# A change to a kernel

A Trainium2 kernel in Tile. Each change is traced through the code before it is run; then its result is given, and at the end why.

## The inputs

From the reference program:

~~~python
D_MODEL = 1024
BATCH = 1
SEQ = 256
DEPTH = 1
EPS = 1e-6
ROPE_THETA = 500000.0
ROPE_FRACTION = 4
ROT_HEAD_DIM = 64
ROPE_DIM = ROT_HEAD_DIM // ROPE_FRACTION
Q_BLOCK = 128
MAX_POS_OFFSET = 2048
DA_HEADS = 4
DA_QK_DIM = 64
DA_V_DIM = 2 * DA_QK_DIM
DA_WIDTH = DA_HEADS * DA_V_DIM
DS_HEADS = 8
DS_KV_HEADS = 2
DS_HEAD_DIM = 64
DS_WIDTH = DS_HEADS * DS_HEAD_DIM
IDX_HEADS = 8
IDX_DIM = 64
TOPK_MAX = 256
MEM_TOKENS = 256
MEM_HEADS = 4
MEM_HEAD_DIM = 128
MEM_WIDTH = MEM_HEADS * MEM_HEAD_DIM
PEER_HEADS = 8
PEER_N_KEYS = 128
PEER_N_EXPERTS = PEER_N_KEYS * PEER_N_KEYS
PEER_QUERY_DIM = 128
PEER_HALF = PEER_QUERY_DIM // 2
PEER_TOPK = 16
PEER_CHUNK = 128
DA_Q_COLS = DA_HEADS * 2 * DA_QK_DIM
DA_K_COLS = DA_HEADS * 2 * DA_QK_DIM
DA_V_COLS = DA_WIDTH
DS_Q_COLS = DS_WIDTH
DS_K_COLS = DS_KV_HEADS * DS_HEAD_DIM
DS_V_COLS = DS_KV_HEADS * DS_HEAD_DIM
IX_Q_COLS = IDX_HEADS * IDX_DIM
IX_K_COLS = IDX_DIM
IX_W_COLS = IDX_HEADS
GATE_COLS = 2 * D_MODEL
def setup_inputs(seed=0):
    out = dict(first_inputs(seed))
    for name, value in second_inputs(seed + 1).items():
        if name != "x":
            out[name + "_2"] = value
    return out
def setup_inputs(seed=0):
    import zlib
    import numpy as np
    out = dict(_drawn_inputs(seed))
    spreads = {}
    factors = {'da_subln_g': 3.205,
     'gate_bias': 5.436,
     'norm_mem_g': 8.0,
     'mem_kv_norm_g': 6.952,
     'norm_ffn_g': 2.803,
     'ffn_conv_b_2': 8.0,
     'ple_gate_norm_2': 5.828,
     'rw_a0_2': 4.268,
     'rw_k_k_2': 3.586,
     'rw_k_a_2': 2.727,
     'rw_ln_w_2': 3.106,
     'rw_ln_b_2': 8.0,
     'mla_q_norm_2': 8.0,
     'mla_kv_norm_2': 4.988}
    for name, (base, spread) in spreads.items():
        noise = np.random.default_rng([zlib.crc32(name.encode()), seed]).standard_normal(out[name].shape)
        drawn = base * np.exp(spread * noise) if base else spread * noise
        out[name] = __import__('jax').numpy.asarray(drawn.astype(out[name].dtype))
    for name, factor in factors.items():
        out[name] = (out[name] * factor).astype(out[name].dtype)
    return out
~~~

## The kernel

This version passes the check below. Parts that the changes do not touch are left out, as marked.

~~~python
import math
from contextlib import ExitStack
import numpy as np
import concourse.bacc as bacc
import concourse.bass as bass
import concourse.tile as tile
from concourse import mybir
from concourse._compat import with_exitstack
from concourse.bass_utils import run_bass_kernel_spmd
from concourse.masks import make_identity
F32 = mybir.dt.float32
F32R = mybir.dt.float32r
I32 = mybir.dt.int32
U32 = mybir.dt.uint32
AF = mybir.ActivationFunctionType
OP = mybir.AluOpType
AX = mybir.AxisListType.X
PSUM = bass.MemoryType.PSUM
S = 256
D = 1024
EPS = 1e-6
NEG = -1e30
BIGNEG = -3e38
TWO_PI = 2.0 * math.pi
C1 = 6.28125
C2 = float(np.float32(np.floor((TWO_PI - C1) * 2.0**21) / 2.0**21))
C3 = float(np.float32(TWO_PI - C1 - C2))
PI_SAFE = 3.1415925
# ... lines 29 to 35 stand in the diff
PROJ_W = [512, 512, 512, 512, 392, 512, 512, 512, 512, 512]
COLS = {}
NCOL = 0
for _n, _w in (
    ("norm_mix", 8), ("norm_mem", 8), ("mem_kv", 8), ("norm_ffn", 8), ("subln", 1),
    ("attn0", 8), ("attn1", 8), ("ffn0", 8), ("ffn1", 8), ("pg0", 8), ("pg1", 8),
    ("q_norm", 3), ("kv_norm", 2),
    ("mu", 12), ("mu_wa", 1), ("mu_g", 2), ("w0", 4), ("a0", 4), ("k_k", 4), ("k_a", 4), ("r_k", 4),
    ("cw0", 66), ("cw1", 66), ("cb0", 22), ("cb1", 22),
):
    COLS[_n] = (NCOL, _w)
    NCOL += _w
def blocks(w, kpc, widths):
    k, n = w.shape
    assert sum(widths) == n and k % (128 * kpc) == 0
    out = []
    o = 0
    for wd in widths:
        for c in range(k // (128 * kpc)):
            b = w[c * kpc * 128:(c + 1) * kpc * 128, o:o + wd]
            out.append(b.reshape(kpc, 128, wd).transpose(1, 0, 2).reshape(-1))
        o += wd
    return np.ascontiguousarray(np.concatenate(out))
def blocks_m(w, mt, mper):
    k, n = w.shape
    nk, nm = k // 128, n // mt
    assert k % 128 == 0 and n % mt == 0 and nm % mper == 0
    b = w.reshape(nk, 128, nm // mper, mper, mt).transpose(2, 1, 3, 0, 4)
    return np.ascontiguousarray(b.reshape(-1))
def percol(v):
    v = np.asarray(v).reshape(-1)
    return v.reshape(-1, 128).T
def pad_col(v, n=128):
    o = np.zeros((n, 1), np.float32)
    o[:len(v), 0] = v
    return o
def pack(i):
    f = {}
    f["x"] = i["x"][0]
    f["mem"] = i["mem"][0]
    f["pos"] = np.ascontiguousarray(np.stack([i["positions"][0], i["positions_2"][0]], 0).reshape(2, 2, 128).transpose(2, 0, 1).reshape(128, 4))
    w = i["w_in"][0]
    dsq = w[:, 1536:2048].reshape(D, 2, 4, 64).transpose(0, 2, 1, 3).reshape(D, 512)
    ixk = w[:, 2816:2880]
    w = np.concatenate([
        w[:, 0:512], w[:, 512:1024], dsq, w[:, 2304:2816],
        w[:, 2048:2176], ixk, ixk, w[:, 2176:2304], w[:, 2880:2888],
        w[:, 1024:1536], w[:, 2888:4936],
    ], 1)
    f["w_in"] = blocks(w, 4, PROJ_W)
    f["w_ba"] = blocks(i["w_branch_a"][0], 4, [512, 512])
    wb = i["w_branch_b"][0].reshape(2, 4, 64, D).transpose(1, 0, 2, 3).reshape(512, D)
    f["w_bb"] = blocks(wb, 4, [512, 512])
    f["w_out"] = blocks(i["w_out"][0], 4, [512, 512])
    f["w_mq"] = blocks_m(i["w_mem_q"][0], 128, 2)
    f["w_mk"] = blocks_m(i["w_mem_kv"][0][:, :512], 128, 2)
    f["w_mv"] = blocks(i["w_mem_kv"][0][:, 512:], 4, [512])
    f["w_mo"] = blocks(i["w_mem_o"][0], 4, [512, 512])
    f["w_pq"] = blocks_m(i["peer_w_q"][0], 128, 2)
    f["subk"] = np.ascontiguousarray(i["peer_sub_keys"][0].transpose(1, 3, 0, 2).reshape(128, 1024))
    f["u"] = np.ascontiguousarray(i["peer_u"][0].reshape(64, 2, 128, 8, 128).transpose(0, 4, 1, 3, 2).reshape(64, 128, 2048))
    f["v"] = np.ascontiguousarray(i["peer_v"][0].reshape(64, 2, 128, 1024).transpose(0, 2, 1, 3).reshape(64, 128, 2048))
    h = i["hyb_w_in_2"][0]
    f["w_hq"] = blocks_m(h[:, 0:1024], 128, 2)
    f["w_hv"] = blocks(h[:, 1024:1536], 4, [512])
    f["w_hr"] = blocks_m(h[:, 1536:3072], 128, 2)
    f["w_hl"] = blocks_m(h[:, 3072:3200], 128, 1)
    f["w_hg"] = blocks_m(h[:, 3200:3360], 80, 2)
# ... lines 104 to 149 left out
def block_kernel(ctx: ExitStack, tc: tile.TileContext, a: dict, out: bass.AP, start=0, stop=99):
    nc = tc.nc
    V, A, G, T = nc.vector, nc.scalar, nc.gpsimd, nc.tensor
    const = ctx.enter_context(tc.tile_pool(name="const", bufs=1))
    wraw = ctx.enter_context(tc.tile_pool(name="wraw", bufs=3))
    whi = ctx.enter_context(tc.tile_pool(name="whi", bufs=5))
    wlo = ctx.enter_context(tc.tile_pool(name="wlo", bufs=5))
    hT = ctx.enter_context(tc.tile_pool(name="hT", bufs=1))
    sm = ctx.enter_context(tc.tile_pool(name="sm", bufs=2))
    pa = ctx.enter_context(tc.tile_pool(name="pa", bufs=4, space=PSUM))
    pp = ctx.enter_context(tc.tile_pool(name="pp", bufs=4, space=PSUM))
    def pool(name, bufs):
        return tc.tile_pool(name=name, bufs=bufs, reuse_waits="tile")
    def acc(name="acc"):
        return pa.tile([128, 512], F32, name=name, tag="acc")
    def bank(name="bank"):
        return pp.tile([128, 512], F32, name=name, tag="bank")
# ... lines 167 to 186 left out
        V.tensor_scalar(out=v, in0=x, scalar1=mul, scalar2=add, op0=OP.mult, op1=OP.add)
        t = sm.tile([128, n], F32, name="rs_t", tag=f"rs_t{n}")
        V.tensor_scalar(out=t.bitcast(I32), in0=v.bitcast(I32), scalar1=1, scalar2=None, op0=OP.logical_shift_right)
        V.tensor_scalar(out=y.bitcast(I32), in0=t.bitcast(I32), scalar1=-1.0, scalar2=1597463007.0, op0=OP.mult, op1=OP.add)
        V.tensor_scalar(out=v, in0=v, scalar1=-0.5, scalar2=None, op0=OP.mult)
# ... lines 192 to 199 left out
    def plan_chunk(name, off, n, size, eng=None, pieces=None):
        for i in pieces if pieces is not None else range(-(-n // size)):
            where[name, off, i] = len(plan)
            plan.append((name, off, n, size, i, eng or V))
    def plan_a(name, kpc, widths, nk):
        off = 0
        for wd in widths:
            for _ in range(nk // kpc):
                plan_chunk(name, off, kpc * wd, (1024 // wd) * wd)
                off += 128 * kpc * wd
    def plan_b(name, nk, nm, mper, mt=128):
        sz = nk * mt
        for m0 in range(0, nm, mper):
            plan_chunk(name, m0 * 128 * sz, mper * sz, (1024 // sz) * sz)
# ... lines 214 to 229 left out
            hi = whi.tile([128, 1024], F32R, name="hi")
# ... lines 231 to 256 left out
        T.matmul(ps, l[0], r[0], start=first, stop=False)
        T.matmul(ps, l[0], r[1], start=False, stop=False)
        T.matmul(ps, l[1], r[0], start=False, stop=last)
    def lin_a(name, kpc, widths, xT, nk, cons):
        get = xT if callable(xT) else (lambda k: (xT[0][:, k, :], xT[1][:, k, :]))
        off = 0
        n0 = 0
        for wd in widths:
# ... lines 265 to 275 left out
            for t in range(2):
                cons(t, n0, wd, ps[t])
            n0 += wd
# ... lines 279 to 290 left out
    def split(ps, hi, lo, scale=None):
# ... lines 292 to 299 left out
        hi = p.tile([128, nk, 256], F32R, name=name + "h", tag=f"Th{nk}")
# ... lines 301 to 329 left out
    def add_resid(t, n0, wd, ps):
        V.tensor_tensor(out=xr[:, t, n0:n0 + wd], in0=xr[:, t, n0:n0 + wd], in1=ps[:, :wd], op=OP.add)
# ... lines 332 to 334 left out
        V.tensor_scalar(out=k, in0=ang, scalar1=1.0 / TWO_PI, scalar2=shift, op0=OP.mult, op1=OP.add)
# ... lines 336 to 339 left out
        V.scalar_tensor_tensor(out=r, in0=k, scalar=-C1, in1=ang, op0=OP.mult, op1=OP.add)
        V.scalar_tensor_tensor(out=r, in0=k, scalar=-C2, in1=r, op0=OP.mult, op1=OP.add)
        V.scalar_tensor_tensor(out=r, in0=k, scalar=-C3, in1=r, op0=OP.mult, op1=OP.add)
        if shift:
            V.tensor_scalar(out=r, in0=r, scalar1=shift * TWO_PI, scalar2=None, op0=OP.add)
        V.tensor_scalar(out=r, in0=r, scalar1=PI_SAFE, scalar2=-PI_SAFE, op0=OP.min, op1=OP.max)
        A.activation(out=dst, in_=r, func=AF.Sin)
# ... lines 347 to 370 left out
        A.activation(out=e_out, in_=sc[:, :nk], func=AF.Exp, scale=-1.0, bias=mx, accum_out=sums)
    def transpose_p(pool, p0, p1, name="pT"):
        ps = bank("pspt")
        T.transpose(ps[:, 0:128], p0, ident)
# ... lines 375 to 377 left out
        A.copy(out=pT, in_=ps[:, :384])
        return pT
    def stage_mix():
        with ExitStack() as es:
            p1 = es.enter_context(tc.tile_pool(name="mx1", bufs=1))
            p2 = es.enter_context(tc.tile_pool(name="mx2", bufs=2))
            p4 = es.enter_context(tc.tile_pool(name="mx4", bufs=3))
# ... lines 385 to 405 left out
            def cons(t, n0, wd, ps):
                ci = n0 // 512 if n0 < 2048 else (4 if n0 == 2048 else 5 + (n0 - 2440) // 512)
                if ci <= 4:
# ... lines 409 to 411 left out
                    A.copy(out=q[:, :nh * 64], in_=ps[:, :nh * 64])
                    if ci == 4:
                        A.copy(out=dsv[:, t, :], in_=ps[:, 256:384])
                        A.copy(out=ixw[:, t, :], in_=ps[:, 384:392])
# ... lines 416 to 428 left out
                elif ci == 5:
                    A.copy(out=dav[:, t, :], in_=ps)
# ... lines 431 to 496 left out
            for j in range(4):
                pso = acc("ob")
                for r in range(2):
                    pv = []
                    for t in range(2):
# ... lines 502 to 505 left out
                        e = p4.tile([128, 256], F32, name="es", tag="em")
                        sums = sm.tile([128, 1], F32, name="dss", tag="dss")
                        causal_softmax(p4, ps[:, :nk], nk, selb[:, t, :nk], 0.125, e[:, :nk], sums)
                        rs = sm.tile([128, 1], F32, name="dsr", tag="dsr")
                        V.reciprocal(out=rs, in_=sums)
                        pn = p4.tile([128, 256], F32, name="pn", tag="at")
                        V.tensor_scalar(out=pn[:, :nk], in0=e[:, :nk], scalar1=rs, scalar2=None, op0=OP.mult)
                        pv.append(pn)
                    pT = transpose_p(p2, pv[0][:, :128], pv[1])
                    o = pso[r * 64:(r + 1) * 64, 0:256]
                    T.matmul(o, dsv[:, 0, r * 64:(r + 1) * 64], pT[:, 0:256], start=True, stop=False)
                    T.matmul(o[:, 128:256], dsv[:, 1, r * 64:(r + 1) * 64], pT[:, 256:384], start=False, stop=True)
                split(pso[:, 0:256], obT[0][:, j, :], obT[1][:, j, :])
            mix = p1.tile([128, 2, D], F32, name="mix", tag="xs")
            def cons_a(t, n0, wd, ps):
                V.tensor_tensor(out=mix[:, t, n0:n0 + wd], in0=sg[:, t, n0:n0 + wd], in1=ps, op=OP.mult)
            def cons_b(t, n0, wd, ps):
                tmp = p4.tile([128, 512], F32, name="mixt", tag="qtok")
                V.tensor_tensor(out=tmp, in0=sg[:, t, D + n0:D + n0 + wd], in1=ps, op=OP.mult)
                G.tensor_tensor(out=mix[:, t, n0:n0 + wd], in0=mix[:, t, n0:n0 + wd], in1=tmp, op=OP.add)
            lin_a("w_ba", 4, [512, 512], oaT, 4, cons_a)
            lin_a("w_bb", 4, [512, 512], obT, 4, cons_b)
            mT = transpose_split(mix, 8, "mT")
            lin_a("w_out", 4, [512, 512], mT, 8, add_resid)
    def stage_mem():
        with ExitStack() as es:
            p1 = es.enter_context(tc.tile_pool(name="me1", bufs=1))
            p2 = es.enter_context(tc.tile_pool(name="me2", bufs=2))
            mem = p1.tile([128, 2, D], F32, name="mem")
            nc.sync.dma_start(mem, a["mem"].rearrange("(t p) d -> p t d", p=128))
            mT = norm_T(mem, "mem_kv", p1, "memT")
            kT = p1.tile([128, 4, 256], F32, name="mkT")
            def cons_k(m0, mc, ps):
                A.copy(out=kT[:, m0:m0 + mc, :].rearrange("p m n -> p (m n)"), in_=ps)
            lin_b("w_mk", 8, 4, 2, mT, cons_k)
            mv = p1.tile([128, 2, 512], F32, name="mv")
            def cons_v(t, n0, wd, ps):
                A.copy(out=mv[:, t, :], in_=ps)
            lin_a("w_mv", 4, [512], mT, 8, cons_v)
            xT = norm_T(xr, "norm_mem", p1, "xmT")
            qT = p1.tile([128, 4, 256], F32, name="mqT")
            def cons_q(m0, mc, ps):
                A.copy(out=qT[:, m0:m0 + mc, :].rearrange("p m n -> p (m n)"), in_=ps)
            lin_b("w_mq", 8, 4, 2, xT, cons_q)
            oT = (p1.tile([128, 4, 256], F32R, name="moTh"), p1.tile([128, 4, 256], F32R, name="moTl"))
            for h in range(4):
                pst = [bank("psmt") for _ in range(1)][0]
                for t in range(2):
                    ps = bank("psm")
                    T.matmul(ps[:, :256], qT[:, h, t * 128:(t + 1) * 128], kT[:, h, :], start=True, stop=True)
                    e = p2.tile([128, 256], F32, name="me", tag="me")
                    sums = sm.tile([128, 1], F32, name="mes", tag="dss")
                    causal_softmax(p2, ps[:, :256], 256, None, 128.0 ** -0.5, e, sums)
                    rs = sm.tile([128, 1], F32, name="mer", tag="dsr")
                    V.reciprocal(out=rs, in_=sums)
                    pn = p2.tile([128, 256], F32, name="mpn", tag="mpn")
                    V.tensor_scalar(out=pn, in0=e, scalar1=rs, scalar2=None, op0=OP.mult)
                    for b in range(2):
                        o = b * 256 + t * 128
                        T.transpose(pst[:, o:o + 128], pn[:, b * 128:(b + 1) * 128], ident)
                pT = p2.tile([128, 512], F32, name="mpT", tag="mpT")
                A.copy(out=pT, in_=pst)
                pso = acc("mo")
                for b in range(2):
                    T.matmul(pso[:, :256], mv[:, b, h * 128:(h + 1) * 128], pT[:, b * 256:(b + 1) * 256], start=b == 0, stop=b == 1)
                split(pso[:, :256], oT[0][:, h, :], oT[1][:, h, :])
            lin_a("w_mo", 4, [512, 512], oT, 4, add_resid)
    def stage_peer():
        BF = mybir.dt.bfloat16
# ... lines 575 to 583 stand in the diff
            iof = p0.tile([128, 128], F32, name="iof")
            G.iota(iof, pattern=[[1, 128]], base=0, channel_multiplier=0, allow_small_or_imprecise_dtypes=True)
            io2 = p0.tile([128, 128, 2], BF, name="io2")
            V.tensor_copy(io2, iof.unsqueeze(2).to_broadcast([128, 128, 2]))
            gl = {}
            def up(ip):
                uw = weights("u", ip * 128 * 2048)
                ps = bank("psa")
                for m in range(2):
# ... lines 593 to 599 stand in the diff
                p1 = es2.enter_context(pool("pe1", 1))
                p2 = es2.enter_context(pool("pe2", 2))
                xT = norm_T(xr, "norm_ffn", p1, "xpT")
                sk = p1.tile([128, 8, 128], F32, name="sk")
                nc.sync.dma_start(sk, a["subk"].rearrange("p (h k) -> p h k", h=8))
                ia = p1.tile([128, 16, 16], BF, name="ia")
                V.tensor_copy(ia, iof[:, 0:16].unsqueeze(2).to_broadcast([128, 16, 16]))
                qT = p1.tile([128, 8, 256], F32, name="pqT")
                def cons_q(m0, mc, ps):
                    A.copy(out=qT[:, m0:m0 + mc, :].rearrange("p m n -> p (m n)"), in_=ps)
                lin_b("w_pq", 8, 8, 2, xT, cons_q)
                scs = []
                for t in range(2):
                    sc = p1.tile([128, 2, 8, 128], F32, name=f"psc{t}")
                    scs.append(sc)
                    for b in range(2):
                        ps = [bank("pssc") for _ in range(2)]
                        for hh in range(4):
                            h = 4 * b + hh
                            for c in range(2):
                                T.matmul(ps[c][:, hh * 128:(hh + 1) * 128], qT[c * 64:(c + 1) * 64, h, t * 128:(t + 1) * 128],
# ... lines 621 to 628 stand in the diff
                    iu = p1.tile([128, 2, 8, 16], U32, name="iu", tag="iu")
                    def top16(val, idx, src):
                        V.max(out=val[:, 0:8], in_=src)
                        V.max_index(out=idx[:, 0:8], in_max=val[:, 0:8], in_values=src)
                        V.match_replace(out=src, in_to_replace=val[:, 0:8], in_values=src, imm_value=BIGNEG)
                        V.max(out=val[:, 8:16], in_=src)
                        V.max_index(out=idx[:, 8:16], in_max=val[:, 8:16], in_values=src)
                    for h in range(8):
                        for c in range(2):
                            top16(st[:, c, h, :], iu[:, c, h, :], sc[:, c, h, :])
                    ib = p1.tile([128, 2, 8, 16], BF, name="ib", tag="ib")
                    V.tensor_copy(ib, iu)
                    cand = p1.tile([128, 8, 80], F32, name="cand", tag="cand")
                    s0, s1 = st[:, 0], st[:, 1]
                    V.tensor_tensor(out=cand[:, :, 0:16], in0=s1, in1=s0[:, :, 0:1].to_broadcast([128, 8, 16]), op=OP.add)
                    V.tensor_tensor(out=cand[:, :, 16:72].rearrange("p h (a b) -> p h a b", b=8),
                                    in0=s1[:, :, 0:8].unsqueeze(2).to_broadcast([128, 8, 7, 8]),
                                    in1=s0[:, :, 1:8].unsqueeze(3).to_broadcast([128, 8, 7, 8]), op=OP.add)
                    V.tensor_tensor(out=cand[:, :, 72:80], in0=s0[:, :, 8:16], in1=s1[:, :, 0:1].to_broadcast([128, 8, 8]), op=OP.add)
                    best = p1.tile([128, 8, 16], F32, name="best", tag="best")
                    pu = p1.tile([128, 8, 16], U32, name="pu", tag="pu")
                    for h in range(8):
                        top16(best[:, h, :], pu[:, h, :], cand[:, h, :])
                    tu = p1.tile([128, 2, 128], U32, name="tu", tag="tu")
                    pf = pu.rearrange("p h s -> p (h s)")
                    V.tensor_scalar(out=tu[:, 0], in0=pf, scalar1=3, scalar2=None, op0=OP.logical_shift_right)
                    V.tensor_scalar(out=tu[:, 1], in0=pf, scalar1=7, scalar2=None, op0=OP.bitwise_and)
                    tb = p1.tile([128, 2, 128], BF, name="tb", tag="tb")
                    V.tensor_copy(tb, tu)
                    ab = p1.tile([128, 2, 128], BF, name="ab", tag="ab")
                    fc = p1.tile([128, 2, 128], BF, name="fc", tag="fc")
                    V.scalar_tensor_tensor(out=fc[:, 0], in0=tb[:, 0], scalar=9.0, in1=tb[:, 1], op0=OP.is_equal, op1=OP.mult)
                    V.tensor_scalar(out=fc[:, 1], in0=tb[:, 0], scalar1=1.0, scalar2=8.0, op0=OP.is_equal, op1=OP.mult)
                    V.tensor_scalar(out=ab[:, 0], in0=tb[:, 0], scalar1=-1.0, scalar2=0.0, op0=OP.add, op1=OP.max)
                    V.tensor_tensor(out=ab[:, 0], in0=ab[:, 0], in1=fc[:, 0], op=OP.add)
                    V.tensor_tensor(out=ab[:, 1], in0=tb[:, 1], in1=fc[:, 0], op=OP.subtract)
                    V.tensor_tensor(out=ab[:, 1], in0=ab[:, 1], in1=fc[:, 1], op=OP.add)
                    IJ = p1.tile([128, 3, 8, 16], F32, name="IJ", tag="IJ")
                    for c in range(2):
                        rp_ = p2.tile([128, 8, 16, 16], BF, name="irep", tag="irep")
                        A.copy(out=rp_, in_=ib[:, c].unsqueeze(3).to_broadcast([128, 8, 16, 16]))
                        eq = p2.tile([128, 8, 16, 16], BF, name="eq", tag="eq")
                        V.tensor_tensor(out=eq, in0=ab[:, c].rearrange("p (h s) -> p h s", s=16).unsqueeze(2).to_broadcast([128, 8, 16, 16]),
                                        in1=ia.unsqueeze(1).to_broadcast([128, 8, 16, 16]), op=OP.is_equal)
                        V.tensor_tensor(out=eq, in0=eq, in1=rp_, op=OP.mult)
                        for w in (8, 4, 2):
                            V.tensor_tensor(out=eq[:, :, 0:w], in0=eq[:, :, 0:w], in1=eq[:, :, w:2 * w], op=OP.add)
                        V.tensor_tensor(out=IJ[:, c], in0=eq[:, :, 0], in1=eq[:, :, 1], op=OP.add)
                    gd = p1.tile([128, 8, 16], F32, name="gd", tag="gd")
                    V.tensor_tensor(out=gd, in0=best, in1=best[:, :, 0:1].to_broadcast([128, 8, 16]), op=OP.subtract)
                    A.activation(out=gd, in_=gd, func=AF.Exp)
                    gs = sm.tile([128, 8], F32, name="gs", tag="gs")
                    V.tensor_reduce(out=gs, in_=gd, axis=AX, op=OP.add)
                    V.reciprocal(out=gs, in_=gs)
                    V.tensor_tensor(out=IJ[:, 2], in0=gd, in1=gs.unsqueeze(2).to_broadcast([128, 8, 16]), op=OP.mult)
                    ps = bank("psij")
                    for c in range(3):
                        T.transpose(ps[:, c * 128:(c + 1) * 128], IJ[:, c].rearrange("p h s -> p (h s)"), ident)
                    ts = slice(t * 128, (t + 1) * 128)
                    V.tensor_copy(IT[:, ts], ps[:, 0:128])
                    V.tensor_copy(JT[:, ts], ps[:, 128:256])
                    gf = p1.tile([128, 128], F32, name="gf", tag="gf")
                    V.tensor_copy(gf, ps[:, 256:384])
                    for c in range(3):
# ... lines 693 to 704 stand in the diff
                V.tensor_tensor(out=oj, in0=pair(JT).to_broadcast([128, nb, 128, 2]), in1=io2.unsqueeze(1).to_broadcast([128, nb, 128, 2]), op=OP.is_equal)
                ei = oh.tile([128, nb, QI, 2], BF, name="ei", tag="ei")
                V.tensor_tensor(out=ei, in0=pair(IT).to_broadcast([128, nb, QI, 2]), in1=io2[:, q * QI:(q + 1) * QI, :].unsqueeze(1).to_broadcast([128, nb, QI, 2]), op=OP.is_equal)
                og = oh.tile([128, 3, nb, QI, 2], BF, name="og", tag="og")
                for c in range(3):
                    V.tensor_tensor(out=og[:, c], in0=ei, in1=pair(gT[c]).to_broadcast([128, nb, QI, 2]), op=OP.mult)
                ps = bank("psg")
# ... lines 712 to 729 stand in the diff
                V.tensor_tensor(out=glo, in0=g, in1=gh.bitcast(F32), op=OP.subtract)
                for m in range(2):
                    for t in range(2):
                        ts = slice(t * 128, (t + 1) * 128)
                        for hf in range(2):
                            mm3(po[2 * t + hf], (gh[:, m, ts], glo[:, m, ts]), vw(m * 1024 + hf * 512, 512),
                                ip == 0 and m == 0, ip == NP - 1 and m == 1)
            for t in range(2):
                for hf in range(2):
                    add_resid(t, hf * 512, 512, po[2 * t + hf])
    def stage_final1():
        with tc.tile_pool(name="fn1", bufs=1) as p1:
            gb = bcast(p1, a["final1"], D, "f1b")
            r = rms_scale(lambda t: xr[:, t, :], D, 2, p1)
            for t in range(2):
                V.scalar_tensor_tensor(out=xr[:, t, :], in0=xr[:, t, :], scalar=r[:, t:t + 1], in1=gb, op0=OP.mult, op1=OP.mult)
    def stage_hyb():
        with ExitStack() as es:
            per = es.enter_context(tc.tile_pool(name="hper", bufs=1))
            esB = ExitStack()
            sbp = esB.enter_context(tc.tile_pool(name="hsb", bufs=1))
            esA = ExitStack()
            ps1 = esA.enter_context(tc.tile_pool(name="hs1", bufs=1))
            ps2 = esA.enter_context(tc.tile_pool(name="hs2", bufs=2))
            xT = norm_T(xr, "attn0", ps1, "xhT")
            msk = {}
            def mask(name, pattern_fill):
                m = per.tile([128, 128], F32, name="mk_" + name)
                msk[name] = m
                pattern_fill(m)
                return m
            def block_mask(m, bs):
                V.memset(m, 1.0)
                v = m.rearrange("p (c s) -> p c s", s=bs)
                G.affine_select(out=v, in_=v, pattern=[[-bs, 128 // bs], [0, bs]], compare_op=OP.is_ge, fill=0.0, base=0, channel_multiplier=1)
                G.affine_select(out=v, in_=v, pattern=[[bs, 128 // bs], [0, bs]], compare_op=OP.is_ge, fill=0.0, base=bs - 1, channel_multiplier=-1)
            for bs in (8, 16, 32):
                mask(f"b{bs}", lambda m, bs=bs: block_mask(m, bs))
            upS = mask("upS", lambda m: (V.memset(m, 1.0), G.affine_select(out=m, in_=m, pattern=[[1, 128]], compare_op=OP.is_gt, fill=0.0, base=0, channel_multiplier=-1)))
            upI = mask("upI", lambda m: (V.memset(m, 1.0), G.affine_select(out=m, in_=m, pattern=[[1, 128]], compare_op=OP.is_ge, fill=0.0, base=0, channel_multiplier=-1)))
            loS = mask("loS", lambda m: (V.memset(m, 1.0), G.affine_select(out=m, in_=m, pattern=[[-1, 128]], compare_op=OP.is_gt, fill=0.0, base=0, channel_multiplier=1)))
            def mul_mask(name, x, y, sgn=1.0, sub=None):
                m = per.tile([128, 128], F32, name="mk_" + name)
                if sub is None:
                    V.scalar_tensor_tensor(out=m, in0=msk[x], scalar=sgn, in1=msk[y], op0=OP.mult, op1=OP.mult)
                else:
                    V.tensor_tensor(out=m, in0=msk[x], in1=msk[sub], op=OP.subtract)
                    V.scalar_tensor_tensor(out=m, in0=m, scalar=sgn, in1=msk[y], op0=OP.mult, op1=OP.mult)
                msk[name] = m
            mul_mask("n8", "b8", "loS", -1.0)
            mul_mask("n8T", "b8", "upS", -1.0)
            mul_mask("a16T", "b16", "upS", 1.0, sub="b8")
            mul_mask("a32T", "b32", "upS", 1.0, sub="b16")
            mul_mask("s32T", "b32", "upS", 1.0)
            mul_mask("i32T", "b32", "upI", 1.0)
            qkT = sbp.tile([128, 8, 256], F32, name="sqkT")
            def cons_qk(m0, mc, ps):
                dst = qkT[:, m0:m0 + mc, :].rearrange("p m n -> p (m n)")
                if m0 < 4:
                    A.activation(out=dst, in_=ps, func=AF.Copy, scale=0.125)
                else:
                    A.copy(out=dst, in_=ps)
            lin_b("w_hq", 8, 8, 2, xT, cons_qk)
            sv = sbp.tile([128, 2, 512], F32, name="sv")
            def cons_sv(t, n0, wd, ps):
                A.copy(out=sv[:, t, :], in_=ps)
            lin_a("w_hv", 4, [512], xT, 8, cons_sv)
# ... lines 797 to 799 left out
            def shift_mix(ps, m, rows, mucol, dst):
                pf = ps2.tile([128, 257], F32, name="pf", tag="pf")
                V.memset(pf[:, 0:1], 0.0)
                A.copy(out=pf[:rows, 1:257], in_=ps)
# ... lines 804 to 833 left out
            for t in range(2):
# ... lines 835 to 837 left out
                A.copy(out=gv[:, t, :], in_=ps)
# ... lines 839 to 889 left out
            ip = ps1.tile([128, 4, 256], F32, name="ip", tag="nrmT")
            V.reciprocal(out=ip, in_=cum.rearrange("p m c s -> p m (c s)"))
            V.tensor_tensor(out=bet, in0=bet, in1=ip, op=OP.mult)
            V.tensor_tensor(out=kti, in0=kT, in1=ip, op=OP.mult)
            vtk = per.tile([128, 2, 512], F32, name="vtk")
            def to_tok(src, dst):
                for t in range(2):
# ... lines 897 to 899 left out
                    A.copy(out=dst[:, t, :], in_=ps)
# ... lines 901 to 903 left out
            with ExitStack() as es3:
                m1 = es3.enter_context(tc.tile_pool(name="hb1", bufs=1))
                m2 = es3.enter_context(tc.tile_pool(name="hb2", bufs=3))
# ... lines 907 to 918 left out
                for j in range(4):
                    pso = acc("sbo")
                    for r_ in range(2):
# ... lines 922 to 927 left out
                        A.copy(out=z, in_=ps[:, 0:384])
# ... lines 929 to 947 left out
            ps1 = es.enter_context(tc.tile_pool(name="hs3", bufs=1))
# ... lines 949 to 962 left out
            with ExitStack() as es3:
                m1 = es3.enter_context(tc.tile_pool(name="hm1", bufs=1))
                mr = es3.enter_context(tc.tile_pool(name="hmr", bufs=8))
# ... lines 966 to 975 left out
                def ev_copy(dst):
                    def f(ps, g):
                        A.copy(out=dst[:, 4 * g:4 * g + 4, :], in_=ps)
# ... lines 979 to 983 left out
                for t in range(2):
# ... lines 985 to 1030 left out
                    for g in range(2):
# ... lines 1032 to 1035 left out
                        A.copy(out=RH[:, 4 * g:4 * g + 4, 0:64], in_=ps[:, 0:256].rearrange("p (j n) -> p j n", n=64))
# ... lines 1037 to 1054 left out
                    A.copy(out=Yi[:, t, :], in_=ps)
            with ExitStack() as es3:
                m1 = es3.enter_context(tc.tile_pool(name="hc1", bufs=1))
                m2 = es3.enter_context(tc.tile_pool(name="hc2", bufs=1))
# ... lines 1059 to 1062 left out
                for c in range(8):
# ... lines 1064 to 1077 left out
                    A.copy(out=NN[:, c].rearrange("p j n -> p (j n)"), in_=ps[:, 256:512])
# ... lines 1079 to 1131 left out
    def stage_glu(l):
        with ExitStack() as es:
            p1 = es.enter_context(tc.tile_pool(name=f"gl1_{l}", bufs=1))
            p3 = es.enter_context(tc.tile_pool(name=f"gl3_{l}", bufs=3))
            xT = norm_T(xr, f"ffn{l}", p1, "xgT")
            po = [acc("go") for _ in range(4)]
            def up(f):
                w = weights(f"w_f{l}", f * 128 * 2048)
                ps = bank("psf")
                for m in range(2):
                    for k in range(8):
                        mm3(ps[:, m * 256:(m + 1) * 256], w((m * 8 + k) * 128, 128),
                            (xT[0][:, k, :], xT[1][:, k, :]), k == 0, k == 7)
                g = p3.tile([128, 258], F32, name="g", tag="g")
                G.memset(g[:, 0:2], 0.0)
                A.copy(out=g[:, 2:258], in_=ps[:, 0:256])
                c = p3.tile([128, 256], F32, name="c", tag="c")
                V.tensor_scalar(out=c, in0=g[:, 2:258], scalar1=col(f"cw{l}", 44 + f), scalar2=col(f"cb{l}", f), op0=OP.mult, op1=OP.add)
                V.scalar_tensor_tensor(out=c, in0=g[:, 1:257], scalar=col(f"cw{l}", 22 + f), in1=c, op0=OP.mult, op1=OP.add)
                V.scalar_tensor_tensor(out=c, in0=g[:, 0:256], scalar=col(f"cw{l}", f), in1=c, op0=OP.mult, op1=OP.add)
                A.activation(out=c, in_=c, func=AF.Gelu)
                V.tensor_tensor(out=c, in0=c, in1=ps[:, 256:512], op=OP.mult)
                ch = p3.tile([128, 256], F32R, name="ch", tag="ch")
                A.activation(out=ch, in_=c, func=AF.Copy)
                cl = p3.tile([128, 256], F32R, name="cl", tag="cl")
                V.tensor_tensor(out=cl, in0=c, in1=ch.bitcast(F32), op=OP.subtract)
                return ch, cl
# ... lines 1159 to 1165 left out
            nxt = up(0)
            for f in range(22):
                cur = nxt
                if f < 21:
                    nxt = up(f + 1)
# ... lines 1171 to 1174 left out
    def stage_ple(l):
        with ExitStack() as es:
            p1 = es.enter_context(tc.tile_pool(name=f"pl1_{l}", bufs=1))
            p3 = es.enter_context(tc.tile_pool(name=f"pl3_{l}", bufs=2))
# ... lines 1179 to 1185 left out
            def cons_e(t, n0, wd, ps):
                A.copy(out=e[:, t, n0:n0 + wd], in_=ps)
# ... lines 1188 to 1192 left out
            def cons_g(t, n0, wd, ps):
                s = p3.tile([128, 512], F32, name="sgm", tag="sgm")
                A.activation(out=s, in_=ps, func=AF.Sigmoid)
                V.tensor_tensor(out=s, in0=s, in1=e[:, t, n0:n0 + wd], op=OP.mult)
                V.tensor_tensor(out=xr[:, t, n0:n0 + wd], in0=xr[:, t, n0:n0 + wd], in1=s, op=OP.add)
            lin_a(f"w_pg{l}", 4, [512, 512], xT, 8, cons_g)
    def stage_mla():
        with ExitStack() as es:
            p1 = es.enter_context(tc.tile_pool(name="ml1", bufs=1))
            p2 = es.enter_context(tc.tile_pool(name="ml2", bufs=2))
            p4 = es.enter_context(tc.tile_pool(name="ml4", bufs=4))
# ... lines 1204 to 1215 left out
            def cons_c(t, n0, wd, ps):
                if n0 == 0:
                    A.copy(out=cc[:, t, 0:384], in_=ps[:, 0:384])
                    return
                A.copy(out=cc[:, t, 384:640], in_=ps[:, 0:256])
                kr = p4.tile([128, 32], F32, name="kr", tag="kr")
                A.copy(out=kr, in_=ps[:, 256:288])
# ... lines 1223 to 1242 left out
            qr = p1.tile([128, 4, 256], F32, name="qr")
            def cons_q(m0, mc, ps):
                if m0 < 8:
                    A.copy(out=qn[:, m0:m0 + mc, :].rearrange("p m n -> p (m n)"), in_=ps)
                elif m0 < 12:
                    V.tensor_tensor(out=qr[:, m0 - 8:m0 - 8 + mc, :], in0=ps.rearrange("p (m n) -> p m n", n=256), in1=ct.unsqueeze(1).to_broadcast([128, mc, 256]), op=OP.mult)
                else:
                    tmp = p2.tile([128, 2, 256], F32, name="qrs", tag="qrs")
                    V.tensor_tensor(out=tmp, in0=ps.rearrange("p (m n) -> p m n", n=256), in1=stn.unsqueeze(1).to_broadcast([128, mc, 256]), op=OP.mult)
                    V.tensor_tensor(out=qr[:, m0 - 12:m0 - 12 + mc, :], in0=qr[:, m0 - 12:m0 - 12 + mc, :], in1=tmp, op=OP.add)
            lin_b("w_uq", 3, 16, 4, cqT, cons_q)
            kn = p1.tile([128, 8, 256], F32, name="kn")
            def cons_k(m0, mc, ps):
                A.copy(out=kn[:, m0:m0 + mc, :].rearrange("p m n -> p (m n)"), in_=ps)
            lin_b("w_uk", 2, 8, 8, ckT, cons_k)
            vv = p1.tile([128, 2, D], F32, name="vv")
            def cons_v(t, n0, wd, ps):
                A.copy(out=vv[:, t, n0:n0 + wd], in_=ps)
            lin_a("w_uv", 2, [512, 512], ckT, 2, cons_v)
            oT = (p1.tile([128, 8, 256], F32R, name="loTh"), p1.tile([128, 8, 256], F32R, name="loTl"))
            scale = 1.0 / math.sqrt(96.0)
            for j in range(8):
                pso = acc("mlo")
                for r_ in range(2):
                    h = 2 * j + r_
                    hs = slice(r_ * 64, (r_ + 1) * 64)
                    rs_ = slice(32 * (h % 4), 32 * (h % 4) + 32)
                    pv = []
                    for t in range(2):
                        nk = 128 * (t + 1)
                        ts = slice(t * 128, (t + 1) * 128)
                        ps = bank("psl")
                        T.matmul(ps[:, :nk], qn[hs, j, ts], kn[hs, j, :nk], start=True, stop=False)
                        T.matmul(ps[:, :nk], qr[rs_, h // 4, ts], krT[rs_, :nk], start=False, stop=True, tile_position=(32 * (h % 4), 0))
                        e = p4.tile([128, 256], F32, name="le", tag="em")
                        sums = sm.tile([128, 1], F32, name="lss", tag="dss")
                        causal_softmax(p4, ps[:, :nk], nk, causal[:, 128:256] if t == 0 else causal, scale, e[:, :nk], sums)
                        rr = sm.tile([128, 1], F32, name="lsr", tag="dsr")
                        V.reciprocal(out=rr, in_=sums)
                        pn = p4.tile([128, 256], F32, name="lpn", tag="at")
                        V.tensor_scalar(out=pn[:, :nk], in0=e[:, :nk], scalar1=rr, scalar2=None, op0=OP.mult)
                        pv.append(pn)
                    pT = transpose_p(p2, pv[0][:, :128], pv[1])
                    o = pso[hs, 0:256]
                    T.matmul(o, vv[:, 0, h * 64:(h + 1) * 64], pT[:, 0:256], start=True, stop=False)
                    T.matmul(o[:, 128:256], vv[:, 1, h * 64:(h + 1) * 64], pT[:, 256:384], start=False, stop=True)
                split(pso[:, 0:256], oT[0][:, j, :], oT[1][:, j, :])
            lin_a("w_mlo", 4, [512, 512], oT, 8, add_resid)
    def stage_final2():
        with tc.tile_pool(name="fn2", bufs=1) as p1:
            gb = bcast(p1, a["final2"], D, "f2b")
            r = rms_scale(lambda t: xr[:, t, :], D, 2, p1)
            for t in range(2):
                V.scalar_tensor_tensor(out=xr[:, t, :], in0=xr[:, t, :], scalar=r[:, t:t + 1], in1=gb, op0=OP.mult, op1=OP.mult)
    W2 = [512, 512]
    def plan_mix():
        plan_a("w_in", 4, PROJ_W, 8)
        plan_a("w_ba", 4, W2, 4)
        plan_a("w_bb", 4, W2, 4)
        plan_a("w_out", 4, W2, 8)
    def plan_mem():
        plan_b("w_mk", 8, 4, 2)
        plan_a("w_mv", 4, [512], 8)
        plan_b("w_mq", 8, 4, 2)
        plan_a("w_mo", 4, W2, 4)
    def plan_peer():
        plan_b("w_pq", 8, 8, 2)
# ... lines 1310 to 1317 stand in the diff
        plan_a("w_hv", 4, [512], 8)
        plan_b("w_hr", 8, 12, 2)
        plan_b("w_hl", 8, 1, 1)
        plan_b("w_hg", 8, 2, 2, 80)
        plan_a("w_ho", 4, W2, 8)
    def plan_glu(l):
        plan_chunk(f"w_f{l}", 0, 2048, 1024)
        for f in range(22):
            if f < 21:
                plan_chunk(f"w_f{l}", (f + 1) * 128 * 2048, 2048, 1024)
            plan_chunk(f"w_fo{l}", (f // 2) * 128 * 2048, 2048, 1024, pieces=[f % 2])
    def plan_ple(l):
        plan_a(f"w_pp{l}", 2, W2, 2)
        plan_a(f"w_pg{l}", 4, W2, 8)
    def plan_mla():
        plan_a("w_md", 4, [384, 288], 8)
        plan_b("w_uq", 3, 16, 4)
        plan_b("w_uk", 2, 8, 8)
        plan_a("w_uv", 2, W2, 2)
        plan_a("w_mlo", 4, W2, 8)
    stages = [
        (stage_mix, plan_mix), (stage_mem, plan_mem), (stage_peer, plan_peer), (stage_final1, None), (stage_hyb, plan_hyb),
        (lambda: stage_glu(0), lambda: plan_glu(0)), (lambda: stage_ple(0), lambda: plan_ple(0)), (stage_mla, plan_mla),
        (lambda: stage_glu(1), lambda: plan_glu(1)), (lambda: stage_ple(1), lambda: plan_ple(1)), (stage_final2, None),
    ]
    for _, p in stages[start:stop]:
        if p:
            p()
    plan_close()
    load_ahead()
    for s, _ in stages[start:stop]:
        s()
    nc.sync.dma_start(out.rearrange("(t p) d -> p t d", p=128), xr)
def kernel(**inputs):
    i = {k: np.asarray(v) for k, v in inputs.items()}
    f = pack(i)
    nc = bacc.Bacc("TRN2", target_bir_lowering=False, num_devices=1)
    aps = {}
    feed = {}
    for k, v in f.items():
        aps[k] = nc.dram_tensor(f"in_{k}_dram", v.shape, mybir.dt.from_np(v.dtype), kind="ExternalInput").ap()
        feed[f"in_{k}_dram"] = v
    out = nc.dram_tensor("out_0_dram", (S, D), F32, kind="ExternalOutput").ap()
    with tile.TileContext(nc) as tc:
        block_kernel(tc, aps, out)
    nc.finalize()
    res = run_bass_kernel_spmd(nc, [feed], core_ids=[0])
    return res.results[0]["out_0_dram"].reshape(1, S, D)
~~~

## The check

Each version is built for the chip and then run in the instruction-level simulator with its race detector on. The run must end, and the outputs must be finite and agree with the reference within bounds. A version can fail by a data race, a semaphore race, a deadlock, NaN or inf, wrong values, a read of memory that it has not written, or a refusal by the build. The simulator fills memory that was never written with NaN and refuses most reads of bytes that still belong to an earlier tile. Tile gives a tile its slot at its first write; tiles of one tag take their slots in the order in which the code first writes them, while other ready work may be reordered; a deadlock over slots is found when the kernel is built.

## Change 1, to the kernel above

~~~diff
--- before.py
+++ after.py
@@ -29,7 +29,9 @@
 NQ = 4
 RAWS = 3
 AHEAD = 3
-LEAD = 9
+LEAD = 18
+EARLY = 10
+KEEP = LEAD - EARLY - 2
 QI = 128 // NQ
 INV1 = (np.float32(500000.0) ** (-(np.arange(8, dtype=np.float32) * np.float32(2.0)) / np.float32(16))).astype(np.float32)
 INV2 = (np.float32(10000.0) ** (-np.arange(16, dtype=np.float32) / np.float32(16))).astype(np.float32)
@@ -575,9 +577,8 @@
         NP, NB = 64, 16
         with ExitStack() as es:
             p0 = es.enter_context(pool("pe0", 1))
-            gelu_p = es.enter_context(pool("pegl", LEAD + 2))
-            oh = es.enter_context(pool("peo", 2))
-            ge = es.enter_context(pool("pee", 2))
+            gelu_p = es.enter_context(pool("pegl", LEAD - EARLY))
+            gates = [None, p0.tile([128, QI, 256], F32, name="gate1")]
             IT = p0.tile([128, 256], BF, name="IT")
             JT = p0.tile([128, 256], BF, name="JT")
             gT = [p0.tile([128, 256], BF, name=f"gT{c}") for c in range(3)]
@@ -593,7 +594,10 @@
                     for k in range(8):
                         mm3(ps[:, m * 256:(m + 1) * 256], uw((m * 8 + k) * 128, 128),
                             (xT[0][:, k, :], xT[1][:, k, :]), k == 0, k == 7)
-                g = gelu_p.tile([128, 2, 256], F32, name="gl", tag="gl")
+                if ip < EARLY:
+                    g = gates[1][:, 2 * ip:2 * ip + 2, :]
+                else:
+                    g = gelu_p.tile([128, 2, 256], F32, name="gl", tag="gl")
                 A.activation(out=g.rearrange("p m n -> p (m n)"), in_=ps, func=AF.Gelu)
                 gl[ip] = g
             with ExitStack() as es2:
@@ -621,8 +625,6 @@
                                          sk[c * 64:(c + 1) * 64, h, :], start=True, stop=True)
                         for c in range(2):
                             A.copy(out=sc[:, c, 4 * b:4 * b + 4, :].rearrange("p h k -> p (h k)"), in_=ps[c])
-                for ip in range(LEAD):
-                    up(ip)
                 for t in range(2):
                     sc = scs[t]
                     st = p1.tile([128, 2, 8, 16], F32, name="st", tag="st")
@@ -693,12 +695,14 @@
                         V.tensor_copy(gT[c][:, ts], gf)
                         if c < 2:
                             V.tensor_tensor(out=gf, in0=gf, in1=gT[c][:, ts], op=OP.subtract)
-            gp = es.enter_context(pool("peg", 2))
+                for ip in range(LEAD):
+                    up(ip)
+            oh = es.enter_context(pool("peo", 2))
+            ge = es.enter_context(pool("pee", 2))
+            gp = es.enter_context(pool("peg", 1))
+            gates[0] = gp.tile([128, QI, 256], F32, name="gate0")
             po = [acc("po") for _ in range(4)]
-            gate = {}
             def build(q, n0):
-                if n0 == 0:
-                    gate[q] = gp.tile([128, QI, 256], F32, name="gate", tag="gate")
                 nb = NB // 2
                 pair = lambda x: x[:, n0:n0 + NB].rearrange("p (b r) -> p b r", r=2).unsqueeze(2)
                 oj = oh.tile([128, nb, 128, 2], BF, name="oj", tag="oj")
@@ -712,18 +716,21 @@
                 for n in range(NB):
                     for c in range(3):
                         T.matmul(ps[:, n * QI:(n + 1) * QI], oj[:, n // 2, :, n % 2], og[:, c, n // 2, :, n % 2], start=c == 0, stop=c == 2)
-                A.copy(out=gate[q][:, :, n0:n0 + NB].rearrange("p i n -> p n i"), in_=ps.rearrange("p (n i) -> p n i", i=QI))
+                A.copy(out=gates[q % 2][:, :, n0:n0 + NB].rearrange("p i n -> p n i"), in_=ps.rearrange("p (n i) -> p n i", i=QI))
             for n0 in range(0, 256, NB):
                 build(0, n0)
             for ip in range(NP):
-                if ip + LEAD < NP:
-                    up(ip + LEAD)
+                if LEAD <= ip + KEEP < NP:
+                    up(ip + KEEP)
                 q, i0 = divmod(2 * ip, QI)
                 if q + 1 < NQ:
-                    build(q + 1, (i0 // 2) * NB)
+                    f0 = EARLY if q == 0 else 0
+                    b0, b1 = (max(0, x - f0) * 16 // (16 - f0) for x in (i0 // 2, i0 // 2 + 1))
+                    for b in range(b0, b1):
+                        build(q + 1, b * NB)
                 vw = weights("v", ip * 128 * 2048)
                 g = gl.pop(ip)
-                V.tensor_tensor(out=g, in0=g, in1=gate[q][:, i0:i0 + 2, :], op=OP.mult)
+                V.tensor_tensor(out=g, in0=g, in1=gates[q % 2][:, i0:i0 + 2, :], op=OP.mult)
                 gh = ge.tile([128, 2, 256], F32R, name="gh", tag="gh")
                 A.activation(out=gh, in_=g, func=AF.Copy)
                 glo = ge.tile([128, 2, 256], F32R, name="glo", tag="glo")
@@ -1310,8 +1317,8 @@
         for ip in range(LEAD):
             plan_chunk("u", ip * 128 * 2048, 2048, 1024, G)
         for ip in range(64):
-            if ip + LEAD < 64:
-                plan_chunk("u", (ip + LEAD) * 128 * 2048, 2048, 1024)
+            if LEAD <= ip + KEEP < 64:
+                plan_chunk("u", (ip + KEEP) * 128 * 2048, 2048, 1024)
             plan_chunk("v", ip * 128 * 2048, 2048, 1024)
     def plan_hyb():
         plan_b("w_hq", 8, 8, 2)
~~~

### Trace

1. The hunks, in order.
   - Constants: `LEAD` 9→18, new `EARLY = 10`, `KEEP = 18 - 10 - 2 = 6`.
   - Pools: `pegl` goes from 11 slots to 8. `peo` and `pee` open later. `gates[1]` becomes a fixed `[128, 32, 256]` F32 tile in `pe0`.
   - `up`: for `ip < 10` the GELU result goes to rows `2*ip:2*ip+2` of `gates[1]`, otherwise to a `gl` slot.
   - The first `up` loop moves from before the top-k work to after it, still inside `es2`.
   - `peo`, `pee` and `peg` (1 buffer) open after `es2` closes. `gates[0]` is in `peg`.
   - `build` writes `gates[q % 2]`.
   - Main loop: `up(ip + KEEP)` under a new condition, with a new schedule of builds.
   - `plan_peer` gets the same new condition.

2. Constants. `QI = 128 // 4 = 32`, so each q covers 16 values of `ip` (two rows each). Early results occupy rows 0 to 19 of the 32 rows of `gates[1]`, which is in bounds. Results 10 to 17 are eight tiles, and `pegl` has `LEAD - EARLY = 8` slots, so the first loop fills all eight without needing a release.

3. The `gl` ring in the main loop. Does `up` ask for a slot whose release comes only after it in program order?
   - The condition `LEAD <= ip + KEEP < NP` is first true at `ip = 12`, giving `up(18)`.
   - By then `gl.pop(10)` and `gl.pop(11)` have run, with their multiply, copy and subtract already emitted. Live tiles are 12 to 17, six of them; tile 18 makes seven.
   - Tile 18 takes the slot of tile 10, whose last reader is the `glo` subtract at trip 10.
   - Middle trip `ip = 30`: tiles 30 to 35 live, 36 added, seven of eight.
   - Last: `ip = 57` gives `up(63)`; from 58 on none.

   Every index 18 to 63 is made exactly once, six trips before its pop, and tag order is 10, 11, …, 63. No wait points backward.

4. Weight plan against use. The plan after `w_pq` is u0..u17, then per trip an optional u(`ip + 6`) followed by v(`ip`). The code calls `up(ip)` for 18 values, then per trip `up(ip + KEEP)` under the identical condition, then `weights("v", ip * 128 * 2048)`. At `ip = 0` both give only v0; at 12 both give u18, v12; at 58 both give only v58. The builds between them take no weights. The bodies of `weights` and `load_ahead` are left out, but the sequence they see agrees item by item. The first 36 u pieces carry engine `G`, as the first 18 pieces did before; the engine that produces them has not changed in kind.

5. Does build(1) overwrite early GELU values before they are used?
   - For q = 0, `f0 = 10`, and the bounds are `max(0, x - 10) * 16 // 6`.
   - x from 0 to 10 gives 0, so trips 0 to 9 build nothing. Trip 9 evaluates x = 9 and x = 10, both 0.
   - x = 11 gives 2, 12 gives 5, 13 gives 8, 14 gives 10, 15 gives 13, 16 gives 16.
   - Trips 10 to 15 therefore build blocks 0-1, 2-4, 5-7, 8-9, 10-12 and 13-15: all sixteen, none twice.
   - The first overwriting build is emitted at trip 10. The last early value is popped at trip 9, where `V.tensor_tensor(out=g, in0=g, ...)`, the `gh` activation and the `glo` subtract are all emitted.

   The ScalarE evacuation in `build` overlaps those accesses of the same tile, so Tile's access history gives it the write-after-read waits. This suspicion closes on the value 0 at x = 10.

6. The other quarters. For q = 1 and 2, `f0 = 0` and the bounds are x and x + 1, one build per trip.
   - Quarter 0 reads `gates[0]`, fully built by the sixteen `build(0, n0)` calls.
   - Quarter 1 reads `gates[1]`, complete after trip 15, while build(2) overwrites `gates[0]`, whose last read was trip 15.
   - Quarter 2 reads `gates[0]` while build(3) overwrites `gates[1]`, last read at trip 31.
   - Quarter 3 reads `gates[1]` and `q + 1 < NQ` is false.

   Each build fills all 32 rows for 16 tokens, so after sixteen builds no stale GELU row remains.

7. Unwritten bytes. Within quarter 0, `gates[1]` is read only through rows that `up` wrote: row pair `2*ip` of the same `ip`. Rows 20 to 31 are first written by the builds, before trip 16 reads them. `gates[0]` exists before `build(0, 0)`, since `gates[0] = gp.tile(...)` precedes the call. `gates` itself is bound before any `up` runs, and `gates[1]` is created with it.

8. Operand legality of the new views. `g = gates[1][:, 2 * ip:2 * ip + 2, :]` is contiguous, 512 floats per partition, so `g.rearrange("p m n -> p (m n)")` is a plain merge. The in-place multiply has two SBUF inputs, both starting at partition 0, so the quadrant mismatch that the Trainium skill's VectorE page warns of does not arise. `in0` and `in1` lie in different tiles in quarter 0: `gates[1]` or `gl` against `gates[0]`.

9. Moving the first `up` loop. It reads `xT`, written by `norm_T` before it and already read by in-loop `up` calls after `es2` closes in the earlier code. There `peg` opened over the freed region while `xT` was still wanted, which is consistent with the visible tag `Th{nk}` and a `hT` pool; the allocation's default pool is on a line left out. Inside the moved loop nothing else is in flight that needs its result: `psij` banks are evacuated by VectorE copies that do not depend on `up`. Each `psa` bank is released by its own GELU activation, so four banks suffice.

10. Late pools. `peo`, `pee` and `peg` now lie over `pe1`/`pe2` space. What the builds read, `IT`, `JT`, `gT`, `io2`, is all in `p0`, still open. The late writes over released scratch get their waits from `reuse_waits="tile"`. `oj`, `ei`, `og` keep two slots each and are consumed inside the build that makes them.

11. Space. Let M be `pe1` + `pe2`, in KiB. `peo` holds (4 + 1 + 3) × 2 = 16 and `pee` (2 + 2) × 2 = 8.
    - Before, beyond the small `pe0` tiles: 22 + 24 + max(M, 64).
    - After: 32 + 16 + max(M, 16 + 8 + 32 = 56).

    If M is at least 64 the peak grows by 2 KiB; for M of 62 or less it does not grow. The visible `pe1`/`pe2` tiles come to roughly 55 KiB, and `norm_T` scratch, left out, adds to that. The base pools are partly left out too, so no total can be formed; the growth is at most 2 KiB.

12. Numerics and PSUM groups. The output accumulation still runs `ip` 0 to 63 with start at `ip == 0 and m == 0` and stop at 63; the `po` tiles and `build`'s start/stop flags are unchanged. Each GELU value meets the gate of its own rows `i0:i0 + 2`.

13. Weighing. No fault was found. The riskiest new access is build(1) writing `gates[1]` over the early GELU results; it closes on `f0 = EARLY if q == 0 else 0`, which delays the first such write to trip 10. The remaining doubt is up to 2 KiB of extra SBUF against a limit that cannot be summed here, which would end as a build refusal. The forecast is a pass.

Verdict before the run: it passes the check (chance of passing: 82 in 100).

### Result

The version passed the check.

## Why change 1 passed

A near version deadlocked:

~~~text
DeadlockException: Deadlock detected!
Tile pf_14272 (needed by I-14273, InstMemset from kernel.py::808) is waiting for a slot of tag 'pf' (without tag= or offset=, a tile's tag is its name) of pool 'hs2' (bufs=2); all of that tag's slots are held by pf_14201, pf_14207.
Tile gl_5653 (needed by I-5654, InstActivation from kernel.py::600) is waiting for a slot of tag 'gl' (without tag= or offset=, a tile's tag is its name) of pool 'pegl' (bufs=8); all of that tag's slots are held by gl_4221, gl_4282, gl_4343, gl_4404, gl_4465, gl_4526, gl_4587, gl_4648.
[cut]
~~~

From that version to this one:

~~~diff
--- before.py
+++ after.py
@@ -32,4 +32,5 @@
 LEAD = 18
 EARLY = 10
+KEEP = LEAD - EARLY - 2
 QI = 128 // NQ
 INV1 = (np.float32(500000.0) ** (-(np.arange(8, dtype=np.float32) * np.float32(2.0)) / np.float32(16))).astype(np.float32)
@@ -720,6 +721,6 @@
                 build(0, n0)
             for ip in range(NP):
-                if ip + LEAD < NP:
-                    up(ip + LEAD)
+                if LEAD <= ip + KEEP < NP:
+                    up(ip + KEEP)
                 q, i0 = divmod(2 * ip, QI)
                 if q + 1 < NQ:
@@ -1317,6 +1318,6 @@
             plan_chunk("u", ip * 128 * 2048, 2048, 1024, G)
         for ip in range(64):
-            if ip + LEAD < 64:
-                plan_chunk("u", (ip + LEAD) * 128 * 2048, 2048, 1024)
+            if LEAD <= ip + KEEP < 64:
+                plan_chunk("u", (ip + KEEP) * 128 * 2048, 2048, 1024)
             plan_chunk("v", ip * 128 * 2048, 2048, 1024)
     def plan_hyb():
~~~

The place where this could most easily have broken is the `gl` ring. `pegl` has `LEAD - EARLY` = 8 slots, and the first loop fills all eight with results 10 to 17, since results 0 to 9 live in `gates[1]`.

The near version called `up(ip + LEAD)`, so trip 0 asked for result 18. The first slot is freed only by the multiply, copy and subtract of trip 10. The message shows exactly this: `gl_5653` waits, and eight `gl` tiles hold the tag.

Trip 10 could not simply run first. Its `gh` and `glo` take two-slot tags released by earlier trips' matmuls. Those need v weights queued behind later u weights, whose `up` calls pile up on the four `bank` slots. That chain is likely, since the message is cut. The `pf` entry belongs to `stage_hyb` and is likely a consequence.

`if LEAD <= ip + KEEP < NP:` with `KEEP` = 6 makes the first late call `up(18)` at trip 12. Tiles 10 and 11 are done by then, so at most seven of eight are live. `plan_peer` carries the same condition, so weights are still planned in use order. The slot count and order come from the code; the held slots from the message.

On a chip. No chip run of this version is shown, and a pass in the simulator leaves that open.

The trace in hindsight. The forecast was right. Step 3 decided it: `up(18)` first comes at trip 12, with six tiles live and a seventh added, so no request waits on a later release. Step 4 supports it, because the plan and the calls share one condition. One detail in step 7 is wrong: trip 16 reads rows 0 and 1 of `gates[1]`, and rows 20 to 31 are first read from trip 26 on; its conclusion holds, because the builds finish at trip 15. Step 9 leaned on a guess about where `xT` is allocated, which is on left-out lines, and step 4 on the unseen bodies of `weights` and `load_ahead`. The pass settles for this build the space doubt of step 11 (up to 2 KiB more) and the lifetime of `xT` in the simulator. Step 13 ranked the overwrite of `gates[1]` as riskiest, while the near version's deadlock message, raised at the build, shows the `gl` ring as the place that broke; step 3 had already closed it.

To carry over. When a change shrinks a software pipeline's tile ring and parks the earliest results elsewhere, recount at the first loop trip whether the prefetch asks for a slot that only a later trip frees, and check that the weight plan moves with the prefetch distance.
